# A change to a kernel

A Trainium2 kernel in Tile. Each change is traced through the code before it is run; then its result is given, and at the end why.

## The reference

~~~python
import math
import jax, jax.numpy as jnp
from jax import lax
import numpy as np
D_MODEL = 1024
BATCH = 1
SEQ = 1024
DEPTH = 1
HEAD_DIM = 64
MIX_WIDTH = D_MODEL
A_HEADS = (MIX_WIDTH // 2) // HEAD_DIM
A_KV_HEADS = 2
A_GROUP = A_HEADS // A_KV_HEADS
B_HEADS = (MIX_WIDTH // 2) // HEAD_DIM
WINDOW = 128
BLOCK = 128
D_FF = 4 * D_MODEL
EPS = 1e-6
A_Q_W = A_HEADS * HEAD_DIM
A_KV_W = A_KV_HEADS * HEAD_DIM
B_W = B_HEADS * HEAD_DIM
IN_SPLITS = tuple(np.cumsum([A_Q_W, A_KV_W, A_KV_W, B_W, B_W, B_W]).tolist())
IN_WIDTH = A_Q_W + 2 * A_KV_W + 3 * B_W + B_HEADS
kernel_name = "hybrid_swa_sinks_fox_sqrelu"
def rmsnorm(x, g):
    x32 = x.astype(jnp.float32)
    y = x32 * lax.rsqrt(jnp.mean(x32 * x32, axis=-1, keepdims=True) + EPS)
    return (y * g.astype(jnp.float32)).astype(x.dtype)
def alibi_slopes(n):
    return jnp.exp2(-(8.0 / n) * (jnp.arange(n, dtype=jnp.float32) + 1.0))
def swa_sinks_attention(q, k, v, sinks):
    b, s, _, d = q.shape
    nb = s // BLOCK
    scale = 1.0 / math.sqrt(d)
    qb = q.reshape(b, nb, BLOCK, A_KV_HEADS, A_GROUP, d)
    pad = ((0, 0), (BLOCK, 0), (0, 0), (0, 0))
    kp = jnp.pad(k, pad).reshape(b, nb + 1, BLOCK, A_KV_HEADS, d)
    vp = jnp.pad(v, pad).reshape(b, nb + 1, BLOCK, A_KV_HEADS, d)
    kb = jnp.concatenate([kp[:, :-1], kp[:, 1:]], axis=2)
    vb = jnp.concatenate([vp[:, :-1], vp[:, 1:]], axis=2)
    scores = jnp.einsum('bnqkgd,bnskd->bnkgqs', qb, kb).astype(jnp.float32) * scale
    qpos = BLOCK + jnp.arange(BLOCK)
    kpos = jnp.arange(2 * BLOCK)
    dist = qpos[:, None] - kpos[None, :]
    band = (dist >= 0) & (dist < WINDOW)
    first_pad = (jnp.arange(nb) == 0)[:, None, None] & (kpos < BLOCK)[None, None, :]
    valid = band[None] & ~first_pad
    slopes = alibi_slopes(A_HEADS).reshape(A_KV_HEADS, A_GROUP)
    alibi = -slopes[:, :, None, None] * dist.astype(jnp.float32)[None, None]
    scores = scores + alibi[None, None]
    scores = jnp.where(valid[None, :, None, None], scores, -jnp.inf)
    sink = sinks.astype(jnp.float32).reshape(1, 1, A_KV_HEADS, A_GROUP, 1, 1)
    m = jnp.maximum(jnp.max(scores, axis=-1, keepdims=True), sink)
    p = jnp.exp(scores - m)
    denom = jnp.sum(p, axis=-1, keepdims=True) + jnp.exp(sink - m)
    p = (p / denom).astype(v.dtype)
    out = jnp.einsum('bnkgqs,bnskd->bnqkgd', p, vb)
    return out.reshape(b, s, A_HEADS, d)
def forgetting_attention(q, k, v, log_f):
    b, s, h, d = q.shape
    nb = s // BLOCK
    scale = 1.0 / math.sqrt(d)
    c = jnp.cumsum(log_f, axis=1)
    c_keys = jnp.transpose(c, (0, 2, 1))
    qb = jnp.moveaxis(q.reshape(b, nb, BLOCK, h, d), 1, 0)
    cb = jnp.moveaxis(c.reshape(b, nb, BLOCK, h), 1, 0)
    kpos = jnp.arange(s)
    def block_step(args):
        qi, ci, i = args
        sc = jnp.einsum('bqhd,bshd->bhqs', qi, k).astype(jnp.float32) * scale
        bias = jnp.transpose(ci, (0, 2, 1))[..., None] - c_keys[:, :, None, :]
        qpos = i * BLOCK + jnp.arange(BLOCK)
        causal = kpos[None, :] <= qpos[:, None]
        sc = jnp.where(causal[None, None], sc + bias, -jnp.inf)
        p = jax.nn.softmax(sc, axis=-1).astype(v.dtype)
        return jnp.einsum('bhqs,bshd->bqhd', p, v)
    out = lax.map(block_step, (qb, cb, jnp.arange(nb)))
    return jnp.moveaxis(out, 0, 1).reshape(b, s, h, d)
def setup_inputs(seed: int = 0) -> dict:
    key = jax.random.key(seed)
    ks = jax.random.split(key, 14)
    f32 = jnp.float32
    x = jax.random.normal(ks[0], (BATCH, SEQ, D_MODEL), f32)
    attn_norm_g = 1.0 + 0.02 * jax.random.normal(ks[1], (D_MODEL,), f32)
    w_in = jax.random.normal(ks[2], (D_MODEL, IN_WIDTH), f32) * D_MODEL ** -0.5
    b_forget = 2.0 + 0.5 * jax.random.normal(ks[3], (B_HEADS,), f32)
    q_norm_a = 1.0 + 0.02 * jax.random.normal(ks[4], (HEAD_DIM,), f32)
    k_norm_a = 1.0 + 0.02 * jax.random.normal(ks[5], (HEAD_DIM,), f32)
    sink_logits = 0.5 * jax.random.normal(ks[6], (A_HEADS,), f32)
    q_norm_b = 1.0 + 0.02 * jax.random.normal(ks[7], (HEAD_DIM,), f32)
    k_norm_b = 1.0 + 0.02 * jax.random.normal(ks[8], (HEAD_DIM,), f32)
    w_out = jax.random.normal(ks[9], (MIX_WIDTH, D_MODEL), f32) * MIX_WIDTH ** -0.5
    mlp_norm_g = 1.0 + 0.02 * jax.random.normal(ks[10], (D_MODEL,), f32)
    w_up = jax.random.normal(ks[11], (D_MODEL, D_FF), f32) * D_MODEL ** -0.5
    w_down = jax.random.normal(ks[12], (D_FF, D_MODEL), f32) * D_FF ** -0.5
    return {"x": x, "attn_norm_g": attn_norm_g, "w_in": w_in, "b_forget": b_forget,
            "q_norm_a": q_norm_a, "k_norm_a": k_norm_a, "sink_logits": sink_logits,
            "q_norm_b": q_norm_b, "k_norm_b": k_norm_b, "w_out": w_out,
            "mlp_norm_g": mlp_norm_g, "w_up": w_up, "w_down": w_down}
def reference(x, attn_norm_g, w_in, b_forget, q_norm_a, k_norm_a, sink_logits,
              q_norm_b, k_norm_b, w_out, mlp_norm_g, w_up, w_down):
    b, s, _ = x.shape
    for _layer in range(DEPTH):
        xn = rmsnorm(x, attn_norm_g)
        proj = jnp.einsum('bsd,de->bse', xn, w_in)
        qa, ka, va, qb, kb, vb, f_logit = jnp.split(proj, IN_SPLITS, axis=-1)
        qa = rmsnorm(qa.reshape(b, s, A_HEADS, HEAD_DIM), q_norm_a)
        ka = rmsnorm(ka.reshape(b, s, A_KV_HEADS, HEAD_DIM), k_norm_a)
        va = va.reshape(b, s, A_KV_HEADS, HEAD_DIM)
        out_a = swa_sinks_attention(qa, ka, va, sink_logits)
        qb = rmsnorm(qb.reshape(b, s, B_HEADS, HEAD_DIM), q_norm_b)
        kb = rmsnorm(kb.reshape(b, s, B_HEADS, HEAD_DIM), k_norm_b)
        vb = vb.reshape(b, s, B_HEADS, HEAD_DIM)
        log_f = jax.nn.log_sigmoid(f_logit.astype(jnp.float32) + b_forget.astype(jnp.float32))
        out_b = forgetting_attention(qb, kb, vb, log_f)
        mixed = jnp.concatenate([out_a.reshape(b, s, A_Q_W), out_b.reshape(b, s, B_W)], axis=-1)
        x = x + jnp.einsum('bse,ed->bsd', mixed, w_out)
        hn = rmsnorm(x, mlp_norm_g)
        hid = jnp.square(jax.nn.relu(jnp.einsum('bsd,df->bsf', hn, w_up)))
        x = x + jnp.einsum('bsf,fd->bsd', hid, w_down)
    return x
_drawn_inputs = setup_inputs
def setup_inputs(seed=0):
    import zlib
    import numpy as np
    out = dict(_drawn_inputs(seed))
    spreads = {}
    factors = {'attn_norm_g': 4.898,
     'q_norm_a': 8.0,
     'k_norm_a': 8.0,
     'q_norm_b': 8.0,
     'k_norm_b': 8.0,
     'mlp_norm_g': 8.97,
     'sink_logits': 8.0}
    for name, (base, spread) in spreads.items():
        noise = np.random.default_rng([zlib.crc32(name.encode()), seed]).standard_normal(out[name].shape)
        drawn = base * np.exp(spread * noise) if base else spread * noise
        out[name] = __import__('jax').numpy.asarray(drawn.astype(out[name].dtype))
    for name, factor in factors.items():
        out[name] = (out[name] * factor).astype(out[name].dtype)
    return out
~~~

## The kernel

This version passes the check below. Parts that the changes do not touch are left out, as marked.

~~~python
import math
from contextlib import ExitStack, nullcontext
import concourse.bass as bass
import concourse.tile as tile
from concourse import mybir
from concourse._compat import with_exitstack
F32 = mybir.dt.float32
F32R = mybir.dt.float32r
BF16 = mybir.dt.bfloat16
AF = mybir.ActivationFunctionType
ALU = mybir.AluOpType
AX = mybir.AxisListType
PSUM = bass.MemoryType.PSUM
P = 128
D = 1024
S = 1024
KT = D // P
NT = S // P
HD = 64
NH = 8
FF = 4096
NF = FF // P
NJ = NF // 2
EPS = 1e-6
WN = 392
NW = 7
NWARM = 8
HPO = 8000
HPA = 5000
NU = 4
NS = 4
DEPTH = 2
ORDER_B = (0, 2, 1, 3)
ORDER_END = (1, 3, 0, 2)
PACE = (
    0, 0, 0, 0, 0, 0, 8, 10,
    9, 10, 11, 12, 13, 14, 15, 16,
    19, 20, 21, 22, 23, 24, 25, 26,
    27, 28, 29, 30, 31, 32, 33, 34,
    36, 38, 39, 41, 42, 43, 45, 46,
)
BIG = 1e30
@with_exitstack
def hybrid_layer(
    ctx: ExitStack,
    tc: tile.TileContext,
    xT: bass.AP,
    x: bass.AP,
    vecs: bass.AP,
    w_a0: bass.AP,
    w_a1: bass.AP,
    w_b: bass.AP,
    w_o: bass.AP,
    w_u: bass.AP,
    w_d: bass.AP,
    yT: bass.AP,
):
    nc = tc.nc
    def mm(out, lhsT, rhs, start, stop):
        return nc.tensor.matmul(out, lhsT, rhs, start=start, stop=stop)
    def split(hi, lo, src, hi_eng, lo_eng):
        if hi_eng is nc.scalar:
            hi_eng.copy(hi, src)
        else:
            hi_eng.tensor_copy(hi, src)
        lo_eng.tensor_tensor(out=lo, in0=src, in1=hi.bitcast(F32), op=ALU.subtract)
    def rsqrt(pool, out, t, shape, tag):
        r0 = pool.tile(shape, F32, tag=tag + "r0", name="r0")
        u = pool.tile(shape, F32, tag=tag + "u", name="u")
        nc.scalar.activation(r0, t, AF.Ln)
        nc.scalar.activation(r0, r0, AF.Exp, scale=-0.5)
        nc.vector.tensor_tensor(out=u, in0=r0, in1=r0, op=ALU.mult)
        nc.vector.tensor_tensor(out=u, in0=u, in1=t, op=ALU.mult)
        nc.vector.tensor_scalar(
            out=u, in0=u, scalar1=-0.5, scalar2=1.5, op0=ALU.mult, op1=ALU.add
        )
        nc.vector.tensor_tensor(out=out, in0=r0, in1=u, op=ALU.mult)
    cp = ctx.enter_context(tc.tile_pool(name="cp", bufs=1))
    ident = cp.tile([P, P], F32, name="ident")
    nc.gpsimd.memset(ident, 0.0)
    nc.gpsimd.affine_select(
        out=ident, in_=ident, pattern=[[-1, P]], compare_op=ALU.not_equal,
        fill=1.0, base=0, channel_multiplier=1,
    )
    ident_b = cp.tile([P, P], BF16, name="ident_b")
    nc.vector.tensor_copy(ident_b, ident)
    ones1 = cp.tile([P, 1], F32, name="ones1")
    nc.vector.memset(ones1, 1.0)
    vt = cp.tile([P, 36], F32, name="vt")
# ... lines 90 to 92 left out
        vt[:, a:b] for a, b in ((0, 8), (8, 16), (16, 20), (20, 28), (28, 36))
    )
    nsnk = cp.tile([P, NH], F32, name="nsnk")
    nc.vector.tensor_scalar_mul(nsnk, snk, -1.0)
    gqk = cp.tile([P, 2], F32, name="gqk")
    for i in range(2):
        nc.vector.tensor_tensor(
            out=gqk[:, i : i + 1], in0=vec[:, 2 * i : 2 * i + 1],
            in1=vec[:, 2 * i + 1 : 2 * i + 2], op=ALU.mult,
        )
    nc.vector.tensor_scalar_mul(gqk, gqk, -0.25 / math.sqrt(HD))
    rstd = cp.tile([P, NT], F32, name="rstd")
    ep2 = cp.tile([P, NT], F32, name="ep2")
    rqk = cp.tile([P, NT, 6], F32, name="rqk")
    mix_d = tc.dram_tile([KT, P, S], F32, name="mix_d")
    part_d = tc.dram_tile([KT, P, S], F32, name="part_d")
    h_d = tc.dram_tile([KT, P, S], F32, name="h_d")
    hid_d = tc.dram_tile([7, NJ, P, 512], F32, name="hid_d")
    c_d = tc.dram_tile([NH, S], F32, name="c_d")
    rd_d = tc.dram_tile([2 * NH, S], F32, name="rd_d")
    nm_a, dn_a = (cp.tile([P, NH, NT], F32, name=name) for name in ("nm_a", "dn_a"))
    dn_b = [cp.tile([P, 2, NT], F32, name=f"dn_b{i}") for i in range(2)]
    st_in = ExitStack()
    xg_p = st_in.enter_context(tc.tile_pool(name="xg_p", bufs=1, side="left"))
    xh = xg_p.tile([P, KT, S], F32R, name="xh")
    xl = xg_p.tile([P, KT, S], F32R, name="xl")
    wp = st_in.enter_context(tc.tile_pool(name="wp", bufs=1, side="left"))
    at = ExitStack()
    ap1 = at.enter_context(tc.tile_pool(name="ap1", bufs=1, side="right"))
    ap2 = at.enter_context(tc.tile_pool(name="ap2", bufs=1, side="right"))
    maskd = ap2.tile([P, P], F32, tag="mt", name="maskd", bufs=2)
    nc.gpsimd.memset(maskd, 0.0)
    nc.gpsimd.affine_select(
        out=maskd, in_=maskd, pattern=[[-1, P]], compare_op=ALU.is_ge,
        fill=BIG, base=0, channel_multiplier=1,
    )
    mask_b = cp.tile([P, P], BF16, name="mask_b")
    nc.vector.tensor_copy(mask_b, maskd)
    qk_t = lambda name: ap1.tile([P, NT, 384], F32, tag="qk", name=name, bufs=2)
    def w_tiles():
        return [
            wp.tile([P, WN], dt, tag=tag, name=tag, bufs=n)
            for tag, dt, n in (("wr", F32, 3), ("wh", F32R, 8), ("wl", F32R, 8))
        ]
    st0 = ExitStack()
    ps0 = st0.enter_context(tc.tile_pool(name="ps0", bufs=1, space=PSUM))
    qps = [ps0.tile([P, 512], F32, name=f"qps{t}") for t in range(NT)]
    warm = ap2.tile([P, 512], BF16, tag="u", name="warm", bufs=NU)
    nc.vector.memset(warm, 0.0)
    for _ in range(NWARM):
        mm(qps[7], warm[:, :P], warm, True, True)
    halves = [slice(c * 512, (c + 1) * 512) for c in range(2)]
    for k in range(KT):
        xr = ap2.tile([P, S], F32, tag="s", name="xr", bufs=NS)
        wr, wh, wl = w_tiles()
        nc.sync.dma_start(xr[:, halves[0]], xT[k * P : (k + 1) * P, halves[0]])
        nc.sync.dma_start(wr[:, :384], w_a0[:, k, :])
        nc.sync.dma_start(xr[:, halves[1]], xT[k * P : (k + 1) * P, halves[1]])
        split(wh[:, :384], wl[:, :384], wr[:, :384], nc.vector, nc.gpsimd if k else nc.vector)
        for cs in halves:
            nc.scalar.activation(xh[:, k, cs], xr[:, cs], AF.Copy, scale=ga[:, k : k + 1])
            nc.vector.scalar_tensor_tensor(
                out=xl[:, k, cs], in0=xr[:, cs], scalar=ga[:, k : k + 1],
                in1=xh[:, k, cs].bitcast(F32), op0=ALU.mult, op1=ALU.subtract,
            )
        passes = ((xh, wh), (xh, wl), (xl, wh))
# ... lines 159 to 162 left out
        for t, j in order:
            x_, w_ = passes[j]
            mm(
                qps[t][:, :384], x_[:, k, t * P : (t + 1) * P], w_[:, :384],
                k == 0 and j == 0, k == KT - 1 and j == 2,
            )
    q0 = qk_t("q0")
# ... lines 170 to 174 left out
    pa = psa.enter_context(tc.tile_pool(name="pa", bufs=1, space=PSUM, reuse_waits="tile"))
    psd = ExitStack()
    pd = psd.enter_context(tc.tile_pool(name="pd", bufs=2, space=PSUM, reuse_waits="tile"))
    def load_w(src, n):
        his, los = [], []
        for k in range(KT):
            wr, wh, wl = w_tiles()
            nc.sync.dma_start(wr[:, :n], src[:, k, :])
            with tc.high_priority(offset=HPO):
                split(wh[:, :n], wl[:, :n], wr[:, :n], nc.scalar, nc.gpsimd)
            his.append(wh)
            los.append(wl)
        return his, los
    def proj(w, n, t):
        his, los = w
        ps = pd.tile([P, 512], F32, tag="pd", name="ps")
        tsl = slice(t * P, (t + 1) * P)
        for k in range(KT):
            mm(ps[:, :n], xh[:, k, tsl], his[k][:, :n], k == 0, False)
            mm(ps[:, :n], xh[:, k, tsl], los[k][:, :n], False, False)
            mm(ps[:, :n], xl[:, k, tsl], his[k][:, :n], False, k == KT - 1)
        return ps
    def qknorm(x, nh, tlo, thi, r=None):
        n = thi - tlo
        w = nh * HD
        sq = ap2.tile([P, 1024], F32, tag="sq", name="sq", bufs=1)
        sqv = sq[:, : n * w].rearrange("p (t c) -> p t c", t=n)
        xv = x[:, tlo:thi, :w]
        nc.gpsimd.tensor_tensor(out=sqv, in0=xv, in1=xv, op=ALU.mult)
        ss, r0, u = (
            ap2.tile([P, 16], F32, tag=tag, name=tag, bufs=2)[:, : n * nh]
# ... lines 206 to 218 left out
        nc.scalar.activation(r0, r0, AF.Exp, scale=-0.5)
# ... lines 220 to 222 left out
        if r is None:
            rv = ap2.tile([P, 16], F32, tag="r", name="r", bufs=2)[:, : n * nh]
# ... lines 225 to 236 left out
    def split_v(src, name):
        v = ap1.tile([P, NT, P], F32R, tag="v", name=name, bufs=2)
        nc.vector.tensor_copy(v[:, :, :HD], src)
        nc.gpsimd.tensor_tensor(
            out=v[:, :, HD:], in0=src, in1=v[:, :, :HD].bitcast(F32), op=ALU.subtract
        )
        return v
    def q_split(hi, lo, src, gain):
        nc.scalar.activation(hi, src, AF.Copy, scale=gain)
        nc.vector.scalar_tensor_tensor(
            out=lo, in0=src, scalar=gain, in1=hi.bitcast(F32), op0=ALU.mult, op1=ALU.subtract
        )
    def turn(x, col, w, c, name):
        pt = pa.tile([P, 512], F32, tag="tr", name=name, bufs=2)
        for j in range(4):
            nc.tensor.transpose(
                pt[:w, j * P : (j + 1) * P], x[:, 4 * c + j, col : col + w], ident
            )
        return pt
    qa = {}
    rows_of = [slice(h * HD, (h + 1) * HD) for h in range(2)]
    def tiles_q_a(g, c):
        for j in range(2):
            qa[g, j, c] = ap2.tile([P, 2, 512], F32R, tag="q1", name=f"q1a{g}{j}", bufs=4)
    def make_q_a(g, c, j):
        x, col = (((q0, 0), (q3, 0)), ((q3, P), (q3, 2 * P)))[g][j]
        q1 = qa[g, j, c]
        pt = turn(x, col, P, c, "ptq")
        for h in range(2):
            r, ro = rows_of[h], rows_of[1 - h]
            q_split(q1[r, h, :], q1[ro, h, :], pt[r, :], gqk[r, 0:1])
    def make_q_b(x, p):
        q1 = [ap2.tile([P, S], F32R, tag="q1", name=f"q1b{p}{h}", bufs=4) for h in range(2)]
        for c in range(2):
            cs = slice(c * 512, (c + 1) * 512)
            pt = turn(x, 0, P, c, "ptq")
            for h in range(2):
                r, ro = rows_of[h], rows_of[1 - h]
                q_split(q1[h][r, cs], q1[h][ro, cs], pt[r, :], gqk[r, 1:2])
        return q1
    k2_of = [ap2.tile([P, S], F32R, name=f"k2z{i}") for i in range(2)]
    def k_split(k1, i, src, cs, both):
        r, ro = rows_of[i], rows_of[1 - i]
        nc.scalar.copy(k1[r, cs], src)
        nc.scalar.copy(k1[ro, cs], src)
        for rr in (r, ro) if both else (r,):
            nc.vector.tensor_tensor(
                out=k2_of[i][rr, cs], in0=src, in1=k1[r, cs].bitcast(F32), op=ALU.subtract
            )
    def make_k_a(x, col):
        k1 = [ap2.tile([P, S], F32R, tag="k1", name=f"k1a{g}", bufs=2) for g in range(2)]
        for c in range(2):
            cs = slice(c * 512, (c + 1) * 512)
            pt = turn(x, col, P, c, "ptk")
            for g in range(2):
                k_split(k1[g], g, pt[rows_of[g], :], cs, True)
        return k1
    def make_k_b(x, col, p, h):
        k1 = ap2.tile([P, S], F32R, tag="k1", name=f"k1b{p}{h}", bufs=2)
        if p == 0:
            nc.gpsimd.memset(k2_of[h][rows_of[1 - h], :].bitcast(F32), 0.0)
        for c in range(2):
            cs = slice(c * 512, (c + 1) * 512)
            pt = turn(x, col + h * HD, HD, c, "ptk")
            k_split(k1, h, pt[:HD, :], cs, False)
        return k1
    def evict_pt(pt, cols):
        hi = ap2.tile([P, 512], F32R, tag="pth", name="pth", bufs=2)
        lo = ap2.tile([P, 512], F32R, tag="ptl", name="ptl", bufs=2)
        nc.scalar.copy(hi[:, cols], pt[:, cols])
        nc.vector.tensor_tensor(
            out=lo[:, cols], in0=pt[:, cols], in1=hi[:, cols].bitcast(F32), op=ALU.subtract
        )
        return hi, lo
    wa1 = load_w(w_a1, 392)
    rt = cp.tile([P, NT], F32, name="rt")
    for t in range(NT):
        xq = ap2.tile([P, S], F32, tag="s", name="xq", bufs=NS)
# ... lines 315 to 323 left out
    z = ap2.tile([P, NT, NH], F32, name="z")
# ... lines 325 to 333 left out
    def forget_gates():
        zf = z.rearrange("p t h -> p (t h)")
        zt = ap2.tile([P, 4, NT * NH], F32, tag="sq", name="zt", bufs=1)
# ... lines 337 to 354 left out
        lft = ap2.tile([NH, S], F32, tag="s", name="lft", bufs=NS)
        cT = ap2.tile([NH, S], F32, tag="s", name="cT", bufs=NS)
        for c in range(2):
            pt = pa.tile([P, 512], F32, tag="tr", name="ptf", bufs=2)
# ... lines 359 to 361 left out
        onef = ap2.tile([NH, NT, P], F32, tag="bias", name="onef", bufs=2)
# ... lines 363 to 369 left out
        off = ap2.tile([NH, NT], F32, name="off")
# ... lines 371 to 383 left out
    for c in range(2):
        make_q_a(0, c, 0)
    va = [split_v(q0[:, :, 256 + g * HD : 256 + (g + 1) * HD], f"va{g}") for g in range(2)]
    with tc.high_priority(offset=HPA):
        for t in range(0, NT, 2):
# ... lines 389 to 392 left out
    ab = [ap2.tile([P, 4, 256], F32, tag="bias", name=f"ab{g}", bufs=2) for g in range(2)]
    dist = ap2.tile([P, 256], F32, tag="mt", name="dist", bufs=2)
    nc.gpsimd.iota(
        dist, pattern=[[-1, 256]], base=P, channel_multiplier=1,
        allow_small_or_imprecise_dtypes=True,
    )
    nc.gpsimd.affine_select(
        out=dist, in_=dist, pattern=[[-1, 256]], compare_op=ALU.is_ge, fill=BIG,
        base=P, channel_multiplier=1,
    )
    nc.gpsimd.affine_select(
        out=dist, in_=dist, pattern=[[1, 256]], compare_op=ALU.is_ge, fill=BIG,
        base=-1, channel_multiplier=-1,
# ... lines 406 to 408 left out
    def scores_a(g, i):
        lo = 0 if i else P
        kr = slice(max(i - 1, 0) * P, max(i - 1, 0) * P + 256)
        pts = [
            ap2.tile([P, 2, 256], F32, tag=("u", "s")[j], name=f"sa{j}", bufs=(NU, NS)[j])
# ... lines 414 to 416 left out
        for h in range(2):
            sp = pa.tile([P, 2, 256], F32, tag="sc", name="sp", bufs=2)
            for j in range(2):
                qs = qa[g, j, i // 4][:, h, (i % 4) * P : (i % 4 + 1) * P]
                mm(sp[:, j, :], qs, k1a[g][:, kr], True, False)
                pe = mm(sp[:, j, :], qs, k2_of[g][:, kr], False, True)
            for j in range(2):
                hh = 2 * j + h
# ... lines 425 to 438 left out
    def mix_a(pts, g, i):
        pv = pa.tile([P, 512], F32, tag="pv", name="pv", bufs=2)
        kbs = ([i - 1] if i else []) + [i]
        for n, kb in enumerate(kbs):
            tp = pa.tile([P, 512], F32, tag="tr", name="tpa", bufs=2)
            c0 = (kb - i + 1) * P
            for hh in range(4):
                nc.tensor.transpose(
                    tp[:, hh * P : (hh + 1) * P], pts[hh // 2][:, hh % 2, c0 : c0 + P], ident
                )
            hi, lo_ = evict_pt(tp, slice(0, 512))
            mm(pv, va[g][:, kb, :], hi, n == 0, False)
            mm(pv, va[g][:, kb, :], lo_, False, n == len(kbs) - 1)
        tmp = ap2.tile([HD, 512], F32, tag="cmb", name="tmp", bufs=1)
        nc.scalar.copy(tmp, pv[HD:, :])
        mt = ap2.tile([P, 2, P], F32, tag="mt", name="mta", bufs=2)
        hv = lambda a: a.rearrange("p (j h q) -> p h j q", j=2, h=2)
        for h in range(2):
            nc.vector.tensor_tensor(
                out=mt[h * HD : (h + 1) * HD], in0=hv(pv[:HD, :])[:, h], in1=hv(tmp)[:, h],
                op=ALU.add,
            )
        for j in range(2):
            nc.sync.dma_start(mix_d[2 * g + j, :, i * P : (i + 1) * P], mt[:, j, :])
    def inverse_to(first, dn, n):
        pt = pa.tile([P, 512], F32, tag="tr", name="ptn", bufs=2)
        nc.tensor.transpose(pt[: n * NT, :P], dn.rearrange("p h t -> p (h t)"), ident)
        rd = ap2.tile([NH * NT, P], F32, tag="rdt", name="rd", bufs=1)
        nc.vector.reciprocal(rd[: n * NT], pt[: n * NT, :P])
        nc.sync.dma_start(
            rd_d[first : first + n].rearrange("h (t q) -> (h t) q", q=P), rd[: n * NT]
        )
    def inverse_a():
        es = ap2.tile([P, NH, NT], F32, name="es")
        nc.vector.tensor_tensor(
            out=es, in0=nm_a, in1=snk.unsqueeze(2).to_broadcast([P, NH, NT]), op=ALU.add
        )
        nc.scalar.activation(es, es, AF.Exp)
        nc.vector.tensor_tensor(out=dn_a, in0=dn_a, in1=es, op=ALU.add)
        inverse_to(0, dn_a, NH)
    marks = []
    def paced():
        return tc.issue_after(marks[-1]) if marks else nullcontext()
    def project_b(p):
        got = {}
        def tile_t(t):
            if t == 0:
                got["w"] = load_w(w_b[p], 384)
                qkb[p] = qk_t(f"qkb{p}")
            qk = qkb[p]
            with paced():
                ps = proj(got["w"], 384, t)
            with tc.high_priority(offset=HPO):
                nc.scalar.copy(qk[:, t, :], ps[:, :384])
            if t % 4 == 3:
                with tc.high_priority(offset=HPA):
                    qknorm(qk, 4, t - 3, t + 1, rqk)
        return [lambda t=t: tile_t(t) for t in range(NT)]
    heads = {}
    def prep_q(p):
        heads[p, "q"] = make_q_b(qkb[p], p)
    def prep_k(p, h):
        heads[p, "k1", h] = make_k_b(qkb[p], P, p, h)
        cb = ap2.tile([P, S], F32, tag="bias", name=f"cb{p}{h}", bufs=2)
        nc.sync.dma_start(cb, c_d[2 * p + h].partition_broadcast(P))
        heads[p, "cb", h] = cb
    def prep_v(p, h):
        c0 = 256 + h * HD
        heads[p, "v", h] = split_v(qkb[p][:, :, c0 : c0 + HD], f"vb{p}{h}")
    def scores_b(p, qp, h):
        q1, k1, k2, cb = heads[p, "q"][h], heads[p, "k1", h], k2_of[h], heads[p, "cb", h]
        probs = []
        for i in (2 * qp, 2 * qp + 1):
            nk = (i + 1) * P
            pr = ap2.tile(
# ... lines 514 to 516 left out
            nm = ap2.tile([P, 4], F32, tag="nm", name="nmb", bufs=4)
            dn = ap2.tile([P, 4], F32, tag="dn", name="dnb", bufs=4)
            qs = q1[:, i * P : (i + 1) * P]
            for c in range((nk + 511) // 512):
                n = min(512, nk - c * 512)
                ne = max(n, 256)
                ks = slice(c * 512, c * 512 + ne)
                sp = pa.tile([P, 512], F32, tag="sc", name="spb", bufs=2)
                last = (c + 1) * 512 >= nk
                mm(sp[:, :ne], qs, k1[:, ks], True, False)
                mm(sp[:, :ne], qs, k2[:, ks], False, not last)
                if last:
                    pe = mm(sp[:, n - P : n], ident_b, mask_b, False, True)
                nc.vector.tensor_tensor_reduce(
                    out=pr[:, c * 512 : c * 512 + n], in0=sp[:, :n],
# ... lines 532 to 545 left out
            else:
                nc.gpsimd.tensor_tensor(
                    out=pr[:, :nk], in0=pr[:, :nk],
                    in1=dn[:, 1:2].to_broadcast([P, nk]), op=ALU.mult,
                )
        marks.append(pe.ins)
        return probs
    def mix_b(probs, p, qp, h):
        r = slice(h * HD, (h + 1) * HD)
        pv = pa.tile([P, 512], F32, tag="pv", name="pvb", bufs=2)
        for b in range(qp + 1):
            tp = pa.tile([P, 512], F32, tag="tr", name="tpb", bufs=2)
            diag = b == qp
            for qi in range(2):
                for par in range(2):
                    if diag and qi == 0 and par == 1:
                        continue
                    kb = 2 * b + par
# ... lines 564 to 566 left out
                    )
            hi, lo = evict_pt(tp, slice(P if diag else 0, 512))
            if diag:
                nc.gpsimd.memset(hi[:, :P].bitcast(F32), 0.0)
                nc.gpsimd.memset(lo[:, :P].bitcast(F32), 0.0)
            hv = hi.rearrange("p (q k c) -> p q k c", q=2, k=2)
            lv = lo.rearrange("p (q k c) -> p q k c", q=2, k=2)
            pvo = pv[:, :256].rearrange("p (q c) -> p q c", q=2)
            for par in range(2):
                st = heads[p, "v", h][:, 2 * b + par, :]
                mm(pvo, st, hv[:, :, 1 - par, :], b == 0 and par == 0, False)
                mm(pvo, st, lv[:, :, 1 - par, :], False, diag and par == 1)
        tmp = ap2.tile([HD, 512], F32, tag="cmb", name="tmpb", bufs=1)
        nc.scalar.copy(tmp[:, :256], pv[HD:, :256])
        mt = ap2.tile([P, 256], F32, tag="mt", name="mtb", bufs=2)
        nc.vector.tensor_tensor(out=mt[r, :], in0=pv[:HD, :256], in1=tmp[:, :256], op=ALU.add)
        ms = slice(qp * 256, (qp + 1) * 256)
        if p < 3:
            nc.sync.dma_start(mix_d[4 + p, r, ms], mt[r, :])
        else:
            split(mh[7][r, ms], ml[7][r, ms], mt[r, :], nc.scalar, nc.vector)
    qkb = {}
    mh, ml = {}, {}
    pend = []
    def prep(f, *a):
        with tc.high_priority(offset=HPA):
            return f(*a)
    def drain(n):
        while len(pend) > n:
            prep(pend.pop(0))
    def unit(score, mix):
        got = prep(score)
        pend.append(lambda: mix(got))
        drain(DEPTH)
    fillers = []
    def fill(rest=False):
        while fillers and (rest or fillers[0][0] <= len(marks)):
            fillers.pop(0)[1]()
    def ahead(p, u):
        if p > 3:
            return
        if u == 4:
            prep(prep_q, p)
        if u == 5:
            prep(prep_k, p, 0)
        if u == 6:
            prep(prep_v, p, 0)
        if u == 7:
            prep(prep_k, p, 1)
    def heads_a(g):
        for i in range(NT):
            unit(lambda: scores_a(g, i), lambda got, i=i: mix_a(got, g, i))
            if g:
                ahead(0, i)
            if (g, i) in ((0, 4), (1, 0)):
                tiles_q_a(1, g)
                for j in range(2):
                    prep(make_q_a, 1, g, j)
            fill()
    def heads_b(p):
        for u in range(8):
            qp, h = (ORDER_END if p == 3 and u > 3 else ORDER_B)[u % 4], u // 4
            unit(lambda: scores_b(p, qp, h), lambda got, qp=qp, h=h: mix_b(got, p, qp, h))
            if u == DEPTH:
                prep(prep_v, p, 1)
                if p:
                    prep(inverse_to, 6 + 2 * p, dn_b[(p - 1) % 2], 2)
                else:
                    prep(inverse_a)
            ahead(p + 1, u)
            fill()
    pda = ExitStack()
    o = {}
    def slot(tag, name, shape, dt=F32, pool="zl"):
        return o[pool].tile([P] + shape, dt, tag=tag, name=name, bufs=1)
    def out_start():
        st_in.close()
        psd.close()
        o["zl"] = ctx.enter_context(
            tc.tile_pool(name="zl", bufs=1, side="left", reuse_waits="tile")
        )
        o["pm0"] = pda.enter_context(
            tc.tile_pool(name="pm0", bufs=1, space=PSUM, reuse_waits="tile")
        )
        mix_tiles(7)
        for e in range(4):
            load_mix(e)
    MIX = {7: "m0", 0: "m1", 1: "m2", 2: "m3", 3: "m4", 4: "m1", 5: "m2", 6: "m3"}
    def mix_tiles(e):
        m = slot(MIX[e], f"mix{e}", [2, S], F32R)
        mh[e], ml[e] = m[:, 0, :], m[:, 1, :]
    def load_mix(e):
        mix_tiles(e)
        m = slot(f"w{5 + e % 2}", "mix", [S])
        nc.sync.dma_start(ml[e].bitcast(F32), mix_d[e])
        for h in range(2):
            nc.sync.dma_start(m[rows_of[h], :], rd_d[2 * e + h].partition_broadcast(HD))
        nc.vector.tensor_tensor(out=m, in0=ml[e].bitcast(F32), in1=m, op=ALU.mult)
        split(mh[e], ml[e], m, nc.scalar, nc.gpsimd)
    nout = [0]
    def out_weights(dt, e0):
        i = nout[0] = nout[0] + 1
        wr = o["zl"].tile([P, 4, P], F32, tag="wor", name="wor", bufs=2)
        nc.sync.dma_start(wr, w_o[dt][:, e0 : e0 + 4, :])
        w = slot(f"w{i % 2}", "wos", [2, 4, P], F32R)
        split(w[:, 0], w[:, 1], wr, nc.scalar, nc.gpsimd)
        return w[:, 0], w[:, 1]
    def out_products(ps, w, es):
        wh, wl = w
        for e in es:
            j = e % 4
            for c in range(2):
                cs = slice(c * 512, (c + 1) * 512)
                mm(ps[c], wh[:, j, :], mh[e][:, cs], j == 0, False)
                mm(ps[c], wh[:, j, :], ml[e][:, cs], False, False)
            for c in range(2):
                cs = slice(c * 512, (c + 1) * 512)
                mm(ps[c], wl[:, j, :], mh[e][:, cs], False, j == 3)
    def first_banks():
        return [o["pm0"].tile([P, 512], F32, tag=f"m{c}", name=f"po{c}") for c in range(2)]
    def out_first(dt):
        xt = slot(f"w{2 + dt % 2}", "xt", [S])
        nc.sync.dma_start(xt, xT[dt * P : (dt + 1) * P, :])
        w = out_weights(dt, 0)
        ps = first_banks()
        with paced():
            out_products(ps, w, range(4))
        t = slot("w4", "pc", [S])
        for c in range(2):
            cs = slice(c * 512, (c + 1) * 512)
            nc.scalar.copy(t[:, cs], ps[c])
            nc.gpsimd.tensor_tensor(out=xt[:, cs], in0=xt[:, cs], in1=t[:, cs], op=ALU.add)
        nc.sync.dma_start(part_d[dt], xt)
    for p in range(4):
        fillers += [(PACE[8 * p + t], f) for t, f in enumerate(project_b(p))]
    fillers.append((0, out_start))
    fillers += [(PACE[32 + dt], lambda dt=dt: out_first(dt)) for dt in range(KT)]
    fillers += [(0, lambda: load_mix(4)), (0, lambda: load_mix(5))]
    fill()
# ... lines 706 to 718 left out
    o["zr"] = ctx.enter_context(
        tc.tile_pool(name="zr", bufs=1, side="right", reuse_waits="tile")
    )
    UP = (1, 2, 3, 6, 7, 5, 4)
    bh, bl = {}, {}
    for i, n in enumerate(UP):
        bh[n] = slot(f"c{2 * i}", f"bh{n}", [4, 512], F32R, "zr")
        bl[n] = slot(f"c{2 * i + 1}", f"bl{n}", [4, 512], F32R, "zr")
    rr = o["zr"].tile([P, S], F32, name="rr")
    left, right = slice(0, 512), slice(512, 1024)
    part = {}
    def h_split(n, t, src, gain):
        hi, lo = bh[n][:, t, :], bl[n][:, t, :]
        nc.scalar.activation(hi, src, AF.Copy, scale=gain)
        nc.vector.scalar_tensor_tensor(
            out=lo, in0=src, scalar=gain, in1=hi.bitcast(F32), op0=ALU.mult, op1=ALU.subtract
        )
    def out_finish(dt, ps):
        t, gain = dt % 4, gm[:, dt : dt + 1]
        h = slot(f"w{2 + dt // 4}", "h", [S])
        nc.sync.dma_start(h, part_d[dt])
        for c, cs in enumerate((left, right)):
            nc.vector.tensor_tensor(out=h[:, cs], in0=ps[c], in1=h[:, cs], op=ALU.add)
        nc.sync.dma_start(h_d[dt], h)
        if dt < 4:
            h_split(1, t, h[:, left], gain)
            ts = part["t"] = slot("r1", "ts", [4, 512])
            b12 = part["b12"] = slot("w4", "b12", [512])
            nc.scalar.activation(b12, h[:, right], AF.Copy, scale=gain)
            nc.vector.scalar_tensor_tensor(
                out=ts[:, 0], in0=h[:, left], scalar=gain, in1=b12, op0=ALU.mult, op1=ALU.subtract
            )
            return
# ... lines 752 to 758 left out
        ):
            nc.vector.scalar_tensor_tensor(
                out=ts[:, i], in0=h[:, q], scalar=gain, in1=other, op0=ALU.mult, op1=op
            )
        for i, n, eng in (
            (1, 6, nc.gpsimd), (2, 7, nc.vector), (0, 5, nc.gpsimd), (3, 4, nc.vector)
        ):
            split(bh[n][:, t], bl[n][:, t], ts[:, i], nc.scalar, eng)
    out_finish(0, po_first)
    pda.close()
    psa.close()
    pm = ctx.enter_context(tc.tile_pool(name="pm", bufs=1, space=PSUM, reuse_waits="tile"))
    bank = lambda name: pm.tile([P, 512], F32, tag="m", name=name, bufs=8)
# ... lines 772 to 776 left out
    def minus(out, a, b, eng=nc.vector):
        eng.tensor_tensor(out=out, in0=a, in1=b, op=ALU.subtract)
    def plus(out, a, b, eng=nc.vector):
        eng.tensor_tensor(out=out, in0=a, in1=b, op=ALU.add)
    nw = [4]
    def w_slot(name, shape, dt=F32):
        nw[0] = (nw[0] + 1) % NW
        return slot(f"w{nw[0]}", name, shape, dt)
    raws = {}
    def up_load(j):
        raws[j] = slot(f"r{j % 2}", "wur", [2, KT, P])
        for i in range(2):
            nc.sync.dma_start(raws[j][:, i], w_u[j + i * NJ])
    def up(j):
        if j + 1 < NJ:
            up_load(j + 1)
        raw = raws.pop(j)
        s = slot(("m4", "m0")[j % 2], "wus", [4, 4, P])
        a11, a12, a21, a22 = raw[:, 0, :4], raw[:, 0, 4:], raw[:, 1, :4], raw[:, 1, 4:]
        plus(s[:, 0], a21, a22)
        minus(s[:, 1], s[:, 0], a11)
        minus(s[:, 2], a11, a21)
        minus(s[:, 3], a12, s[:, 1])
        src = {1: a11, 2: a12, 3: s[:, 3], 4: a22, 5: s[:, 0], 6: s[:, 1], 7: s[:, 2]}
        m = {}
        for n in UP:
            w = w_slot("wu", [2, 4, P], F32R)
            split(w[:, 0], w[:, 1], src[n], nc.scalar, nc.vector if n in (2, 6, 5) else nc.gpsimd)
            m[n] = bank(f"pu{n}")
            for k in range(4):
                mm(m[n], w[:, 0, k], bh[n][:, k], k == 0, False)
                mm(m[n], w[:, 0, k], bl[n][:, k], False, False)
                mm(m[n], w[:, 1, k], bh[n][:, k], False, k == 3)
            if n == 1:
                u = slot("m1", "u", [4, 512])
                b = slot("m2", "hb", [4, 512])
                nc.scalar.copy(u[:, 0], m[1])
            if n == 2:
# ... lines 815 to 826 left out
    def up_end(j, b):
        nc.scalar.activation(b, b, AF.Relu)
        nc.scalar.activation(b, b, AF.Square)
        t = slot("m3", "ht", [4, 512])
        b11, b21, b22, b12 = (b[:, i] for i in range(4))
        minus(t[:, 0], b11, b12)
        plus(t[:, 1], b22, t[:, 0])
        minus(t[:, 2], b22, b12)
        minus(t[:, 3], b21, t[:, 1])
        nc.sync.dma_start(hid_d[0:3, j].rearrange("n p c -> p n c"), b[:, :3])
        nc.sync.dma_start(hid_d[3:7, j].rearrange("n p c -> p n c"), t)
    HID = {1: 0, 2: 1, 3: 2, 5: 3, 6: 4, 7: 5, 4: 6}
    tmp = lambda name, n: o["zr"].tile([P, n], F32, tag="tmp", name=name, bufs=1)
    def square_of(dt):
        for cs in (left, right):
            t = rr[:, cs] if dt == 0 else tmp("sq", 512)
            nc.sync.dma_start(t, h_d[dt][:, cs])
            nc.scalar.activation(t, t, AF.Square)
            if dt:
                plus(rr[:, cs], rr[:, cs], t)
    def mean_square():
        ones = tmp("ones", P)
        nc.vector.memset(ones, 1.0)
        for c in range(2):
            cs = slice(c * 512, (c + 1) * 512)
            pr = bank("pms")
            mm(pr, ones, rr[:, cs], True, True)
            nc.vector.tensor_scalar(
                out=rr[:, cs], in0=pr, scalar1=1.0 / D, scalar2=EPS, op0=ALU.mult, op1=ALU.add
            )
            nc.vector.reciprocal(rr[:, cs], rr[:, cs])
    G = 4
    NG = NJ // G
    PHASES = (
        ((1, 7), ("a11", "a21")),
        ((6, 3), ("a22", "a21", "a11", "a12")),
        ((4, 5), ("a22", "a21")),
        ((2,), ("a12",)),
    )
    STEPS = [(f, g) for f in range(len(PHASES)) for g in range(NG)]
    SETS = (("r0", "m4"), ("r1", "m0"), ("m1", "m2"))
    FIRST = (("r0", "m4"), ("c10", "c11"), ("r1", "m0"), ("c12", "c13"))
    NC = 10
    blocks, banks = {}, {}
    ncs, nset = [0], [0]
    def down_load(i):
        f, g = STEPS[i]
        for name in PHASES[f][1]:
            a = blocks[i, name] = slot(f"c{ncs[0] % NC}", "wd" + name, [G, 512], F32, "zr")
            ncs[0] += 1
            n, m = int(name[1]) - 1, int(name[2]) - 1
            r0 = (g * G + m * NJ) * P
            nc.sync.dma_start(
                a, w_d[r0 : r0 + G * P, n * 512 : (n + 1) * 512].rearrange("(j p) d -> p j d", p=P)
            )
    def down_set():
        i = nset[0]
        nset[0] += 1
        return [
            slot(tag, name, [2, 2, 512], F32R, "zr" if tag[0] == "c" else "zl")
            for tag, name in zip(FIRST[i] if i < len(FIRST) else SETS[i % 3], ("hx", "wx"))
        ]
    def down(i):
# ... lines 890 to 895 left out
        for ci in range(2):
            c = slice(2 * ci, 2 * ci + 2)
            q = {name: t[:, c] for name, t in a.items()}
            if f == 0:
# ... lines 900 to 911 left out
            for n in products:
                ps = banks[n]
                raw = w_slot("hr", [2, 512])
                j0 = g * G + 2 * ci
                nc.sync.dma_start(raw, hid_d[HID[n], j0 : j0 + 2].rearrange("j p c -> p j c"))
                x, w = down_set()
                split(x[:, 0], x[:, 1], raw, nc.scalar, nc.vector)
                own = n != products[0] or len(products) == 1 and ci
                split(w[:, 0], w[:, 1], src[n], nc.scalar, nc.vector if own else nc.gpsimd)
                for d in range(4):
                    ds_ = slice(d * P, (d + 1) * P)
                    for k in range(2):
                        first, end = g + ci + k == 0, (g, ci, k) == (NG - 1, 1, 1)
                        mm(ps[d], w[:, 0, k, ds_], x[:, 0, k], first, False)
                        mm(ps[d], w[:, 0, k, ds_], x[:, 1, k], False, False)
                        mm(ps[d], w[:, 1, k, ds_], x[:, 0, k], False, end)
                if (g, ci) == (NG - 1, 1):
                    finish(n, ps)
    sums = {}
    def sum_of(name, i):
        t = sums[name] = slot(f"c{NC + i}", name, [4, 512], F32, "zr")
        return t
    def h_add(c, dt, cs):
        h = slot("m3", "hy", [4, 512])
        nc.sync.dma_start(h, h_d[dt : dt + 4, :, cs].rearrange("t p s -> p t s"))
        r = rr[:, cs].unsqueeze(1).to_broadcast([P, 2, 512])
        for d in (slice(0, 2), slice(2, 4)):
            nc.vector.tensor_tensor(out=c[:, d], in0=c[:, d], in1=r, op=ALU.mult)
            plus(c[:, d], c[:, d], h[:, d])
    def h_sum(c, dt, cs):
        h_add(c, dt, cs)
        nc.sync.dma_start(
            yT[dt * P : (dt + 4) * P, cs].rearrange("(t p) s -> p t s", p=P), c
        )
    def finish(n, ps):
# ... lines 947 to 952 left out
        for d in range(4):
            if n in (1, 7):
                (nc.scalar.copy if n == 1 else nc.vector.tensor_copy)(t[:, d], ps[d])
            elif n == 6:
                plus(t[:, d], ps[d], sums["m1"][:, d])
            elif n == 3:
                m7 = sums["m7"][:, d]
# ... lines 960 to 966 left out
            else:
                y = sums["m1"][:, d]
                nc.vector.tensor_tensor(out=ps[d], in0=ps[d], in1=rr[:, left], op=ALU.mult)
                plus(y, ps[d], y)
                nc.sync.dma_start(yT[d * P : (d + 1) * P, left], y)
        if n == 5:
            h_sum(sums["c21"], 4, left)
            h_sum(sums["m7"], 4, right)
            h_sum(sums["m16"], 0, right)
            h_add(sums["m1"], 0, left)
    up_load(0)
    for j in range(NJ):
        end = up(j)
        if j < NJ - 1:
            end()
        if 1 <= j <= KT:
            square_of(j - 1)
        if j == KT + 1:
            mean_square()
    down_load(0)
# ... lines 987 to 992 left out
_INS = ["xT", "x", "vecs", "w_a0", "w_a1", "w_b", "w_o", "w_u", "w_d"]
def _layout(x, attn_norm_g, w_in, b_forget, q_norm_a, k_norm_a, sink_logits,
            q_norm_b, k_norm_b, w_out, mlp_norm_g, w_up, w_down):
    import numpy as np
    c = np.ascontiguousarray
    rows = lambda w: w.reshape(KT, P, -1).transpose(1, 0, 2)
    cols = lambda g: np.asarray(g).reshape(KT, P).T
    two = lambda g: np.concatenate([g, g]).reshape(P, 1)
    rep = lambda g: np.broadcast_to(np.asarray(g).reshape(1, NH), (P, NH))
    w_in = np.asarray(w_in)
    qa = w_in[:, :512]
    qb, kb, vb = (w_in[:, 768 + 512 * i : 1280 + 512 * i] for i in range(3))
    pair = lambda w, p: w[:, p * P : (p + 1) * P]
    arrays = {
        "xT": np.asarray(x)[0].T,
        "x": np.asarray(x)[0],
        "vecs": np.concatenate(
            [cols(attn_norm_g), cols(mlp_norm_g), two(q_norm_a), two(k_norm_a),
             two(q_norm_b), two(k_norm_b), rep(b_forget), rep(sink_logits)], axis=1
        ),
        "w_a0": rows(np.concatenate([qa[:, :P], w_in[:, 512:768]], axis=1)),
        "w_a1": rows(np.concatenate([qa[:, P:], w_in[:, 2304:]], axis=1)),
        "w_b": np.stack([
            rows(np.concatenate([pair(qb, p), pair(kb, p), pair(vb, p)], axis=1))
            for p in range(4)
        ]),
        "w_o": np.asarray(w_out).reshape(KT, P, KT, P).transpose(2, 1, 0, 3),
        "w_u": np.asarray(w_up).reshape(KT, P, NF, P).transpose(2, 1, 0, 3),
        "w_d": np.asarray(w_down),
    }
    return {n: c(a) for n, a in arrays.items()}
def kernel(**inputs):
    import numpy as np
    import concourse.bacc as bacc
    from concourse.bass_utils import run_bass_kernel_spmd
    nc = bacc.Bacc(
        "TRN2", target_bir_lowering=False, num_devices=1, dynamic_dma_scratch_size=4096
    )
    laid = _layout(**inputs)
    arrays, args = {}, []
    for name in _INS:
        a = laid[name]
        arrays[f"in_{name}_dram"] = a
        args.append(
            nc.dram_tensor(f"in_{name}_dram", a.shape, mybir.dt.from_np(a.dtype), kind="ExternalInput").ap()
        )
    args.append(nc.dram_tensor("out_0_dram", (D, S), F32, kind="ExternalOutput").ap())
    with tile.TileContext(nc, schedule_with_timeline_sim=True) as tc:
        hybrid_layer(tc, *args)
    r = run_bass_kernel_spmd(nc, [arrays], core_ids=[0])
    y = np.asarray(r.results[0]["out_0_dram"])
    return np.ascontiguousarray(y.T).reshape(1, S, D)
~~~

## The check

Each version is built for the chip and then run in the instruction-level simulator with its race detector on. The run must end, and the outputs must be finite and agree with the reference within bounds. A version can fail by a data race, a semaphore race, a deadlock, NaN or inf, wrong values, a read of memory that it has not written, or a refusal by the build. The simulator fills memory that was never written with NaN and refuses most reads of bytes that still belong to an earlier tile. Tile gives a tile its slot at its first write; tiles of one tag take their slots in the order in which the code first writes them, while other ready work may be reordered; a deadlock over slots is found when the kernel is built.

## Change 1, to the kernel above

~~~diff
--- before.py
+++ after.py
@@ -105,6 +105,7 @@
     ep2 = cp.tile([P, NT], F32, name="ep2")
     rqk = cp.tile([P, NT, 6], F32, name="rqk")
     mix_d = tc.dram_tile([KT, P, S], F32, name="mix_d")
+    mixs_d = tc.dram_tile([KT - 1, 2, P, S], F32, name="mixs_d")
     part_d = tc.dram_tile([KT, P, S], F32, name="part_d")
     h_d = tc.dram_tile([KT, P, S], F32, name="h_d")
     hid_d = tc.dram_tile([7, NJ, P, 512], F32, name="hid_d")
@@ -476,6 +477,19 @@
         nc.scalar.activation(es, es, AF.Exp)
         nc.vector.tensor_tensor(out=dn_a, in0=dn_a, in1=es, op=ALU.add)
         inverse_to(0, dn_a, NH)
+    def split_mix(e):
+        for c in range(2):
+            cs = slice(c * 512, (c + 1) * 512)
+            m, q = (ap2.tile([P, 512], F32, tag=n, name=n, bufs=1) for n in ("mixr", "mixn"))
+            hl = ap2.tile([P, 2, 512], F32R, tag="mixs", name="mixs", bufs=1)
+            nc.sync.dma_start(m, mix_d[e][:, cs])
+            for h in range(2):
+                nc.sync.dma_start(q[rows_of[h], :], rd_d[2 * e + h, cs].partition_broadcast(HD))
+            nc.vector.tensor_tensor(out=m, in0=m, in1=q, op=ALU.mult)
+            split(hl[:, 0], hl[:, 1], m, nc.scalar, nc.gpsimd)
+            nc.sync.dma_start(
+                mixs_d[e][:, :, cs].rearrange("c p s -> p c s"), hl.bitcast(F32)
+            )
     marks = []
     def paced():
         return tc.issue_after(marks[-1]) if marks else nullcontext()
@@ -586,7 +600,7 @@
         else:
             split(mh[7][r, ms], ml[7][r, ms], mt[r, :], nc.scalar, nc.vector)
     qkb = {}
-    mh, ml = {}, {}
+    mh, ml, mixt = {}, {}, {}
     pend = []
     def prep(f, *a):
         with tc.high_priority(offset=HPA):
@@ -633,6 +647,11 @@
                     prep(inverse_to, 6 + 2 * p, dn_b[(p - 1) % 2], 2)
                 else:
                     prep(inverse_a)
+            if u == 5:
+                if p:
+                    split_mix(3 + p)
+            if 0 < p < 3 and u in (1, 6):
+                split_mix(2 * p - 2 + (u == 6))
             ahead(p + 1, u)
             fill()
     pda = ExitStack()
@@ -653,16 +672,11 @@
             load_mix(e)
     MIX = {7: "m0", 0: "m1", 1: "m2", 2: "m3", 3: "m4", 4: "m1", 5: "m2", 6: "m3"}
     def mix_tiles(e):
-        m = slot(MIX[e], f"mix{e}", [2, S], F32R)
+        m = mixt[e] = slot(MIX[e], f"mix{e}", [2, S], F32R)
         mh[e], ml[e] = m[:, 0, :], m[:, 1, :]
     def load_mix(e):
         mix_tiles(e)
-        m = slot(f"w{5 + e % 2}", "mix", [S])
-        nc.sync.dma_start(ml[e].bitcast(F32), mix_d[e])
-        for h in range(2):
-            nc.sync.dma_start(m[rows_of[h], :], rd_d[2 * e + h].partition_broadcast(HD))
-        nc.vector.tensor_tensor(out=m, in0=ml[e].bitcast(F32), in1=m, op=ALU.mult)
-        split(mh[e], ml[e], m, nc.scalar, nc.gpsimd)
+        nc.sync.dma_start(mixt[e].bitcast(F32), mixs_d[e].rearrange("c p s -> p c s"))
     nout = [0]
     def out_weights(dt, e0):
         i = nout[0] = nout[0] + 1
@@ -791,7 +805,7 @@
         if j + 1 < NJ:
             up_load(j + 1)
         raw = raws.pop(j)
-        s = slot(("m4", "m0")[j % 2], "wus", [4, 4, P])
+        s = slot(("m0", "m4")[j % 2], "wus", [4, 4, P])
         a11, a12, a21, a22 = raw[:, 0, :4], raw[:, 0, 4:], raw[:, 1, :4], raw[:, 1, 4:]
         plus(s[:, 0], a21, a22)
         minus(s[:, 1], s[:, 0], a11)
@@ -864,8 +878,8 @@
         ((2,), ("a12",)),
     )
     STEPS = [(f, g) for f in range(len(PHASES)) for g in range(NG)]
-    SETS = (("r0", "m4"), ("r1", "m0"), ("m1", "m2"))
-    FIRST = (("r0", "m4"), ("c10", "c11"), ("r1", "m0"), ("c12", "c13"))
+    SETS = (("r0", "m0"), ("r1", "m4"), ("m1", "m2"))
+    FIRST = (("r0", "m0"), ("c10", "c11"), ("r1", "m4"), ("c12", "c13"))
     NC = 10
     blocks, banks = {}, {}
     ncs, nset = [0], [0]
@@ -1026,7 +1040,7 @@
     import concourse.bacc as bacc
     from concourse.bass_utils import run_bass_kernel_spmd
     nc = bacc.Bacc(
-        "TRN2", target_bir_lowering=False, num_devices=1, dynamic_dma_scratch_size=4096
+        "TRN2", target_bir_lowering=False, num_devices=1, dynamic_dma_scratch_size=2048
     )
     laid = _layout(**inputs)
     arrays, args = {}, []
~~~

### Trace

1. Hunks in diff order.
   - `mixs_d`: a new DRAM tile [7, 2, 128, 1024] fp32.
   - `split_mix(e)`: new ap2 tags `mixr`, `mixn` (2 KiB per partition each) and `mixs` (4 KiB), one buffer each. It reads `mix_d[e]` and `rd_d[2e..2e+1]` and writes `mixs_d[e]`.
   - `mixt`: a new dictionary.
   - `heads_b`: calls `split_mix(3 + p)` at u = 5 for p > 0, and `split_mix(2 * p - 2 + (u == 6))` at u = 1 and 6 for p = 1, 2.
   - `mix_tiles` records the whole slot tile. `load_mix` becomes one DMA out of `mixs_d[e]`, and its use of slots w5/w6 goes.
   - `up`, `SETS`, `FIRST`: m0 and m4 trade places.
   - `dynamic_dma_scratch_size` goes from 4096 to 2048.

2. `mixs_d` shape. The indices needed are those passed to `load_mix`: 0 to 3 in `out_start`, 4 and 5 in `fillers`, and 6 presumably in lines 706 to 718, which are left out. Seven entries hold them. Index 7 is built in SBUF by `mix_b` at p = 3 and does not need the DRAM tile.

3. Operands in `split_mix`. `m` and `q` are SBUF fp32 [128, 512]. The multiply runs on VectorE with both inputs starting at partition 0. `split` uses a ScalarE copy into F32R and a GpSimd subtraction, with every operand in SBUF, so the Trainium skill's PSUM rule for GpSimd is not touched. `rd_d[2 * e + h, cs].partition_broadcast(HD)` fills 64 rows for each h, and the two together cover 128. The DMA `mixs_d[e][:, :, cs].rearrange("c p s -> p c s")` gives [128, 2, 512] against `hl` [128, 2, 512]; the partition is dim 0 of the SBUF side. Legal.

4. Do the one-buffer tags lock up? Per trip c, `m` is written by DMA, multiplied, then read by `split`; `hl` is written, then sent out. The next trip's first write waits only on those readers, all earlier in the code. Nothing in the chain needs a later tile of the same tag. This closes.

5. Which calls happen, by hand.
   - p = 1: u = 1 gives e = 0; u = 5 gives e = 4; u = 6 gives e = 1.
   - p = 2: u = 1 gives e = 2; u = 5 gives e = 5; u = 6 gives e = 3.
   - p = 3: u = 5 gives e = 6.

   All seven are made once.

6. Are the inputs of each call written earlier? Rows 0 to 7 of `rd_d` come from `inverse_a` at p = 0, u = 2. Rows `6 + 2 * p` come at u = 2: 8 and 9 for p = 1 (e = 4), 10 and 11 for p = 2 (e = 5), 12 and 13 for p = 3 (e = 6), each ahead of u = 5. `mix_d[4 + p']` for the previous p' is finished by `drain(DEPTH)`: with two pending, the last mix of p' is popped at u = 1 of the next p. `mix_d[0..3]` comes from `heads_a`, drained by p = 0, u = 1. The inputs are sound.

7. Is each `mixs_d[e]` written before `load_mix(e)` reads it? The reads of 0 to 3 sit in `out_start`: `for e in range(4): load_mix(e)`. That filler is `fillers.append((0, out_start))`, directly after the 32 projection fillers, so it is popped in the same `fill` loop as the last one. The last one is `project_b(3)`, t = 7, with `PACE[31]`. The fourth row of eight is 27 to 34, so the value is 34. `out_start` therefore runs in the first `fill` with `len(marks) >= 34`.

8. Which unit is that? `scores_b` appends one mark per unit. The append in `scores_a` would be among its left-out lines, but it need not be guessed. `ahead(3, 4)` calls `prep(prep_q, 3)` at p = 2, u = 4, before that unit's `fill()`. `prep_q` transposes all eight tiles of `qkb[3]`, and in the passing version tile 7 must have been projected by then. So the filler with pace 34 has been popped by the `fill` of p = 2, u = 3 at the latest. With one mark per group-A unit, 16 in all, mark 34 falls at p = 2, u = 1 (16 + 16 + 2), which also agrees with the last PACE value of 46 out of 48 marks.

9. Now the order at p = 2. At u = 1, `split_mix(2)` is called before `fill()`, so e = 2 is written ahead of `out_start`; e = 0 and 1 were written at p = 1. But `split_mix(3)` is called at u = 6, after `out_start` at u = 1 (u = 3 at the latest). `load_mix(3)` then issues `nc.sync.dma_start(mixt[e].bitcast(F32), mixs_d[e]...)` on `mixs_d[3]`, whose only writer is still to be traced.

10. Could tracking of dependencies turn this round? Accesses are recorded in the order of the code. The read of `mixs_d[3]` comes first, so the later write is only a write after a read: it waits for the load, rather than the load for it. No other line writes `mixs_d`. The old `load_mix(3)` read `mix_d[3]` and `rd_d[6..7]`, which existed by then, so the old code had no such hole. The load thus takes 2 × 128 × 1024 fp32 words that were never written.

11. Is the slot used? `out_first(dt)` runs from mark 36 with `out_products(ps, w, range(4))`, which multiplies by `mh[3]` and `ml[3]`. These are the two halves of the unwritten load, summed into `part_d` for every dt. No path overwrites m4 before that: `MIX` gives m4 to e = 3 alone until `up`.

12. The other reads. `load_mix(4)` and `load_mix(5)` follow `PACE[39]` = 46, that is p = 3, u = 5 with 16 A marks, after `split_mix(4)` and `split_mix(5)`. For e = 6, `split_mix(6)` is at p = 3, u = 5; the load's line is left out.

13. The m0/m4 exchange. At j = 0 `wus` takes m0 (last `mix7`) rather than m4 (`mix3`); [4, 4, 128] fp32 is 8 KiB, as is [2, 1024]. `SETS` and `FIRST` trade the same names, so the slot cycle is merely renamed and the releases are tracked. Nothing found.

14. Space. ap2 grows by 8 KiB per partition, and the scratch argument shrinks. The whole total cannot be formed from the printed lines, so a refusal for space stays possible but unsupported.

15. Weighing. The certain fault is the load of `mixs_d[3]` three to five units before its writer, on every schedule, because the order of the code fixes it. NaN in the output products would be its consequence. The forecast is that the simulated run stops on a read of never-written DRAM; the space question ranks well below.

Verdict before the run: it reads memory that it has not written, or goes out of bounds (chance of passing: 4 in 100).

### Result

The version produced NaN or inf.

~~~text
NonfiniteError: mixs_d_82 has 262144 nan elements, 100%
~~~

## Trying a fix

Step 9 found it. The 262144 elements of `mixs_d_82` are 2 × 128 × 1024, one whole entry, here `mixs_d[3]`, all NaN. The repair must call `split_mix(3)` before `out_start`; earlier calls keep the loads where they are.

~~~diff
--- before.py
+++ after.py
@@ -651,6 +651,6 @@
                 if p:
                     split_mix(3 + p)
-            if 0 < p < 3 and u in (1, 6):
-                split_mix(2 * p - 2 + (u == 6))
+            if p < 2 and u in (3, 6):
+                split_mix(2 * p + (u == 6))
             ahead(p + 1, u)
             fill()
~~~

Entries 0 and 1 are now split at p = 0, u = 3 and 6, entries 2 and 3 at p = 1. `heads_a` is drained by p = 0, u = 1 and `inverse_a` runs at u = 2, so the inputs exist. All four precede `out_start`, even if it ran at the start of p = 2. No space is added. A fault after the first NaN load, or in the left-out `load_mix(6)` region, remains the main risk; it weighs modestly. Chance of passing: 84 in 100.

The patched version passed the check.

The passing run bears out the cause. The patch cures it: four calls move earlier, and the rest of the change is kept. It gives up the later placement of entries 0 to 3. Moving only `split_mix(3)`, to p = 1, u = 3, was another place to mend. The m0/m4 exchange and the scratch cut were not tested alone, and the patched version was not run on a chip.

## Why change 1 failed

Outside loops, and without a dependency added by hand, Tile orders a read behind a write only when the write stands earlier in the code. The rule comes from Tile's ordering of accesses; the check's NaN fill makes the breach visible. Before the change, `load_mix(3)` read `mix_d[3]` and `rd_d[6..7]`, both written by p = 0, u = 2. A chip would be harmed too: the load takes leftover DRAM bytes, and `out_products` multiplies them into `part_d`.

The trace in hindsight. The forecast was right in its cause; the checker reported the never-written bytes themselves as NaN. Steps 7 to 10 decided it: the pace 34 of `out_start`, the writer at u = 6, and the order of the code making the write wait. Step 8 rested partly on an assumed mark in `scores_a`, and backed it with `prep_q`, a bound that does not need that mark. The calls of `heads_a` and `heads_b` are not in the printed lines either; the trace takes p = 0 to 3 in order. Step 12 left the load of e = 6 open; the patched version passed with it as it stood. Reaching the simulator settles the space doubt of step 14 and the slot question of step 4 for the build. The pass shows no second fault.

To carry over. When work is moved from a load into an earlier pass through a new DRAM buffer, list for each index the unit that writes it and the filler that reads it, since Tile orders accesses as the code issues them and a late writer merely waits for the read.
